# A change to a kernel

A Trainium2 kernel in raw Bass. Each change is traced through the code before it is run; then its result is given, and at the end why.

## The inputs

From the reference program:

~~~python
D_MODEL = 1024
BATCH = 1
SEQ = 512
DEPTH = 2
EPS = 1e-6
ROPE_THETA = 500000.0
Q_BLOCK = 128
D_FF = 2816
NEG_BIG = -1e30
FORCE_SCORE = 1e9
A_HEADS = 6
A_Q_RANK = 192
A_KV_RANK = 128
A_NOPE = 64
A_ROPE = 32
A_V = 64
B_HEADS = 6
B_KV_GROUPS = 2
B_HPG = B_HEADS // B_KV_GROUPS
B_DH = 64
B_ROT = B_DH // 4
CMP_LEN = 32
CMP_STRIDE = 16
SLC_LEN = 64
SLC_TOPN = 16
WINDOW = 512
C_HEADS = 4
C_DH = 32
C_ROT = C_DH // 4
MIX_WIDTH = A_HEADS * A_V + B_HEADS * B_DH + C_HEADS * 2 * C_DH
A_COLS = A_Q_RANK + A_KV_RANK + A_ROPE
B_COLS = B_HEADS * B_DH + 6 * B_KV_GROUPS * B_DH + 3 * B_HEADS
C_COLS = 3 * C_HEADS * 2 * C_DH
IN_COLS = A_COLS + B_COLS + C_COLS
DEPTH_2 = 1
D_MIX = D_MODEL
ATTN_HEAD_DIM = 64
ATTN_HEADS = (D_MIX // 2) // ATTN_HEAD_DIM
ATTN_WIDTH = ATTN_HEADS * ATTN_HEAD_DIM
DILATED_PATTERNS = ((128, 1), (512, 4), (2048, 16))
ALIBI_MAX_BIAS = 8.0
HGRN_KEY_DIM = 128
HGRN_VAL_DIM = 128
HGRN_HEADS = (D_MIX - ATTN_WIDTH) // HGRN_VAL_DIM
def setup_inputs(seed=0):
    out = dict(first_inputs(seed))
    for name, value in second_inputs(seed + 1).items():
        if name != "x":
            out[name + "_2"] = value
    return out
def setup_inputs(seed=0):
    import zlib
    import numpy as np
    out = dict(_drawn_inputs(seed))
    spreads = {}
    factors = {'ffn1_norm': 3.199,
     'mla_q_norm': 8.0,
     'mla_kv_norm': 5.676,
     'nsa_pe_k': 7.491,
     'diff_lk2': 2.71,
     'diff_sub_norm': 3.958,
     'ffn2_norm': 3.801,
     'norm1_w_2': 3.356,
     'attn_q_norm_w_2': 7.552,
     'attn_k_norm_w_2': 8.0,
     'hgrn_lb_fwd_2': 7.317,
     'hgrn_lb_bwd_2': 8.0,
     'hgrn_out_norm_w_2': 5.171,
     'norm2_w_2': 4.223}
    for name, (base, spread) in spreads.items():
        noise = np.random.default_rng([zlib.crc32(name.encode()), seed]).standard_normal(out[name].shape)
        drawn = base * np.exp(spread * noise) if base else spread * noise
        out[name] = jnp.asarray(drawn.astype(out[name].dtype))
    for name, factor in factors.items():
        out[name] = (out[name] * factor).astype(out[name].dtype)
    return out
~~~

## The kernel

This version passes the check below. Parts that the changes do not touch are left out, as marked.

~~~python
import math
import numpy as np
import concourse.bass as bass
from concourse import mybir
F32 = mybir.dt.float32
F32R = mybir.dt.float32r
BF16 = mybir.dt.bfloat16
I32 = mybir.dt.int32
ALU = mybir.AluOpType
ACT = mybir.ActivationFunctionType
AX = mybir.AxisListType
P = 128
D = 1024
T = 512
LAYERS = 2
KC = D // P
NT = T // P
D_FF = 2816
FFN_ITEMS = D_FF // P
EPS = 1e-6
THETA = 500000.0
NEG = -1e30
A_HEADS, A_QR, A_NOPE, A_ROPE = 6, 192, 64, 32
# ... lines 24 to 27 left out
CMP_LEN, CMP_STRIDE = 32, 16
N_CMP = (T - CMP_LEN) // CMP_STRIDE + 1
# ... lines 30 to 46 left out
MIX_ITEMS = 13
# ... lines 48 to 57 left out
COL_SUB = 96
# ... lines 59 to 63 left out
N_ROWS = ROW_OUT + H_DK + 32
C_ID, C_BLK, C_TRI = 0, 128, 256
# ... lines 66 to 81 left out
    for at, period, first, half in ((C_RA, P, 64, 16), (C_RB, 64, 0, 8), (C_RC, 32, 0, 4)):
# ... lines 83 to 87 left out
        last = np.arange(N_CMP) * CMP_STRIDE + CMP_LEN - 1
        c[:, C_CMP + i * N_CMP:C_CMP + (i + 1) * N_CMP] = np.where(last[None] <= (i * P + p)[:, None], 0, NEG)
    c[:, C_ROWM] = p >= CMP_LEN - 1
    for n, (period, first, rot) in enumerate(((P, 64, A_ROPE), (64, 0, B_ROT), (32, 0, C_ROT))):
# ... lines 92 to 97 left out
    mult = np.zeros(dist.shape)
# ... lines 99 to 109 left out
class Count:
    def __init__(self):
        self.at, self.own, self.reg, self.rate, self.mark = {}, {}, None, {}, {}
# ... lines 113 to 117 left out
    def next(self, sem, n=1, lag=0):
        self.at[sem.name] = self.at.get(sem.name, 0) + n
        return self.value(sem, self.at[sem.name] - lag)
    def skip(self, sem, n=1):
        self.at[sem.name] = self.at.get(sem.name, 0) + n
    def one(self, sem, n=1):
        self.own[sem.name] = self.own.get(sem.name, 0) + n
        return n
    def made(self, sem, lag=0):
        return self.value(sem, self.own.get(sem.name, 0) - lag)
# ... lines 128 to 137 left out
def program(nc, ffn_w, mix_w, second_w, moe_w, x_in, pos_in, cols_in, rows_in, const_in, const2_in, out):
# ... lines 139 to 154 left out
    rows = sb("rows", N_ROWS)
# ... lines 156 to 159 left out
    rms = sb("rms", T)
# ... lines 161 to 167 left out
    bank = [banks[:, b] for b in range(8)]
    def new(*names):
        made = [nc.alloc_semaphore(n) for n in names]
        return made if len(names) > 1 else made[0]
# ... lines 172 to 181 left out
    hid_ready, turned, gu_high = new("hid_ready", "turned", "gu_high")
    down_high_ready, x_high, x_split, cleared, rest_split, y_high, aff_copied = new("down_high_ready", "x_high", "x_split", "cleared", "rest_split", "y_high", "aff_copied")
    piece_high, piece_split = new("piece_high", "piece_split")
    prod_ready, taken_act, taken_dve = new("prod_ready", "taken_act", "taken_dve")
    rot_ready, cos_done, rope_done = new("rot_ready", "cos_done", "rope_done")
    fold_ready, fold_copied, fold_split = new("fold_ready", "fold_copied", "fold_split")
# ... lines 188 to 194 stand in the diff
    keys_ready, diag_mm, diag_put, head_mm, head_out = new("keys_ready", "diag_mm", "diag_put", "head_mm", "head_out")
    logit_ready, logit_max, logit_exp, aff_ready = new("logit_ready", "logit_max", "logit_exp", "aff_ready")
    affT_ready, slotT_ready, slot_ready = new("affT_ready", "slotT_ready", "slot_ready")
# ... lines 198 to 202 left out
    cst = lambda at, n=1, r=slice(0, P): const[r, at:at + n]
    ident = cst(C_ID, P)
    ident16, tri16 = mask16[:, 0:P], mask16[:, P:2 * P]
    cmp16 = lambda i: mask16[:, 2 * P + i * N_CMP:2 * P + (i + 1) * N_CMP]
    col = lambda at, r=slice(0, P): cols[r, at:at + 1]
# ... lines 208 to 210 left out
    QB, KB = chunks(9728, 3), chunks(11264, 4)
    VB = view(13312, NT * 256, a=NT)
    GATE = view(14336, NT * 18, a=NT)
    KCMP, VCMP, HID = view(14408, N_CMP), view(14440, 2 * 64, a=2), view(14568, 2 * N_CMP, a=2)
    QC, KCc = chunks(14640, 2), chunks(15664, 2)
    VC = view(16688, NT * 256, a=NT)
    assert 16688 + 1024 <= 18432
    LAM, CB = small[:, 0:4], small[:, 4:8]
# ... lines 219 to 222 left out
    MIXED_HI, MIXED_LO = h_lo, h_hi
# ... lines 224 to 232 left out
    TURN, VALUES = 3, 4
# ... lines 234 to 287 left out
        return dict(terms=terms, p0=p0, rows=rows_, n=n, dst=dst, scale=scale, need=need, free=free, add=add, piece=piece)
    FRESH_HI = rounded("fresh_hi", "mix", 14336, 4096).rearrange("p (b n) -> p b n", b=2)
    def piece(item, at, width, c0, n, jobs, fresh=2, turns=2):
        cut = lambda a: a[:, item % SLOTS, 0:KC * width].rearrange("p (k n) -> p k n", k=KC)[:, :, c0:c0 + n]
# ... lines 292 to 299 left out
    def feats(outs, v_hi=h_hi, v_lo=h_lo, add=False):
        return lambda hi, lo: [job([t for k in range(KC) for t in in_parts(hi[:, k, c:c + p0 + m], lo[:, k, c:c + p0 + m], v_hi[:, k, :], v_lo[:, k, :])],
                                   p0, m, T, dst, scale, add=add) for c, m, dst, p0, scale in outs]
# ... lines 303 to 311 left out
    def pieces(plan, width, item, at, fresh=2, turns=2):
# ... lines 313 to 333 left out
        r, at = [], 0
# ... lines 335 to 351 left out
    def project_out(b, hi=MIXED_HI, lo=MIXED_LO):
        r, at = [], 0
        for n, width in enumerate((384, 384, 256)):
            plan = [(c, min(256, width - c), feats([(P * j, P, x[:, 3 * n + c // P + j], 0, None) for j in range(min(2, (width - c) // P))],
                                                   hi, lo, add=True)) for c in range(0, width, 256)]
# ... lines 357 to 359 left out
    def project_second(b):
# ... lines 361 to 363 left out
        r, at = [], 0
        for n in range(11):
            if n < 6:
                plan = [(0, 256, toks(256, [tok[n][:, i] for i in range(NT)])), (256, 128, take(1))]
            else:
                plan = [(0, 256, take(2))] + ([(256, 128, take(1))] if n < 10 else [])
            r += pieces(plan, 384 if n < 10 else 256, b + n, at, turns=3)
# ... lines 371 to 407 stand in the diff
            for m in (2 * n, 2 * n + 1):
                s = slice(64 * (m % 2), 64 * (m % 2) + 64)
# ... lines 410 to 424 stand in the diff
        return [dict(src=[x[:, k] for k in range(KC)], dst=[h[:, k] for k in range(KC)], gain=[col(at + k) for k in range(KC)],
                     rows=[P] * KC, ones=ones, width=D)]
    def norm_final():
        return [dict(norm_x(COL_FINAL)[0], dst=[x[:, k] for k in range(KC)])]
    def norm_mla(l):
        a = COL_MLAQ + 2 * l
        return [dict(src=[CQ[:, 0], CQ[0:64, 1]], dst=[CQ[:, 0], CQ[0:64, 1]], gain=[col(a), col(a + 1, slice(0, 64))],
                     rows=[P, 64], ones=ones, width=A_QR),
# ... lines 433 to 462 left out
    per_layer = 2 * FFN_ITEMS + MIX_ITEMS
# ... lines 464 to 469 left out
    def release(sem_, n):
        counts[sem_.name] = counts.get(sem_.name, 0) + n
# ... lines 472 to 488 left out
    def _(sp):
# ... lines 490 to 497 left out
        def load_loop(n, src, trips):
            with sp.Fori(1, 1 + trips) as i:
                for r in range(SLOTS):
                    done, v = released[n + r]
                    each = released[n + r + 1][1] - v
                    sp.wait_ge(done, (i - 1) * (SLOTS * each) + v)
# ... lines 504 to 517 left out
        for r in range(SECOND_ITEMS):
            if r == 12:
                sp.wait_ge(attended, LAYERS + 1)
# ... lines 521 to 534 left out
        sp.wait_ge(down_used, LAYERS * 2 * FFN_ITEMS * KC + (N_EXPERTS // 2) * KC)
# ... lines 536 to 538 left out
    def _(pool):
# ... lines 540 to 549 left out
        def low_parts():
            for k in range(KC):
                pool.wait_ge(high_ready, c.next(high_ready))
                pool.tensor_tensor(h_lo[:, k], prob[:, k % 2], h_hi[:, k].bitcast(F32), ALU.subtract).then_inc(low_ready, 1)
        def gemm(jobs, parts):
            for n, q in enumerate([j["piece"] for j in jobs if j["piece"]]):
                if n == 1:
                    parts()
                pool.wait_ge(piece_high, c.next(piece_high))
                pool.tensor_tensor(q["lo"], q["raw"], q["hi"].bitcast(F32), ALU.subtract).then_inc(piece_split, 1)
        def transposed(raw, hi, lo):
# ... lines 561 to 569 stand in the diff
                    by = 2 * (a % 4) + e
                    pool.tensor_scalar(v, v, RDEN[:, by:by + 1], u["gate"][e][i] if u["gate"][e] else 1.0, ALU.mult, ALU.mult).then_inc(scaled_ready, 1)
        def mixed_parts():
            transposed(lambda q: h[:, q] if q < 4 else OT[:, q], lambda q: OT_HI[:, q], lambda q: OT_LO[:, q])
        def ffn(base, norm_stage=False):
            def up_low(n):
                w, s = ring[:, (base + n) % SLOTS, 0:2048], W_UP[:, n % 2]
                pool.wait_ge(w_high, c.next(w_high))
                pool.tensor_tensor(s[:, 1], w, s[:, 0].bitcast(F32), ALU.subtract).then_inc(up_split, 1)
            def down_low(n):
                w, s = ring[:, (base + n) % SLOTS, 2048:3072], W_DOWN[:, n % 2]
                pool.wait_ge(w_high, c.next(w_high))
                pool.tensor_tensor(s[:, 1], w, s[:, 0].bitcast(F32), ALU.subtract).then_inc(down_split, 1)
# ... lines 583 to 601 left out
        for l in range(LAYERS):
# ... lines 603 to 605 left out
            gemm(project_one(b + FFN_ITEMS), low_parts)
# ... lines 607 to 609 left out
            for m in range(A_HEADS):
                pool.tensor_copy(KA[64:96, m], KPE[64:96, 0])
# ... lines 612 to 618 stand in the diff
            ffn(b + FFN_ITEMS + MIX_ITEMS)
        pool.dma_start(table[:, 0:N_CONST2], const2_in).then_inc(second_in, 16)
        pool.wait_ge(second_in, 16)
# ... lines 622 to 628 stand in the diff
            for d in range(2):
                pool.wait_ge(scan_ready, c.next(scan_ready))
                pool.wait_ge(decay_ready, c.next(decay_ready, 0))
                pool.tensor_tensor(pair(DD[d][:, 0], NT), BC[d][:, :, P:P + 1].to_broadcast([P, NT, P]),
                                   cum(d), ALU.subtract).then_inc(diff_ready, 1)
        total_less_cum()
        for m in range(H_HEADS):
            pool.wait_ge(head_mm, c.next(head_mm, 1, lag=1))
            pool.memset(AT, 0.0).then_inc(keys_ready, 1)
            pool.tensor_tensor(KSUM, pair(K2[0][:, m], NT), pair(K2[1][:, m], NT), ALU.add).then_inc(keys_ready, 1)
            for n, w in enumerate(LEVELS):
                for d in range(2):
                    if n == 0:
                        pool.wait_ge(fac_ready, c.next(fac_ready))
                    pool.wait_ge(decay_ready, c.next(decay_ready, 1, lag=4))
                    v = cum(d).rearrange("p i (j w) -> p i j w", w=2 * w)
                    r = w if d else w - 1
                    pool.tensor_tensor(DD[d][:, n % 2].rearrange("p (i j w) -> p i j w", i=NT, w=2 * w), v,
                                       v[:, :, :, r:r + 1].to_broadcast([P, NT, 64 // w, 2 * w]), ALU.subtract).then_inc(diff_ready, 1)
# ... lines 648 to 661 left out
        def moe_step(n, last=False):
            if not last or n + 4 < 16:
# ... lines 664 to 667 left out
                pool.tensor_tensor(lo[:, 1024:POOL_COLS], w[:, 1024:POOL_COLS], hi[:, 1024:POOL_COLS], ALU.subtract).then_inc(up_split, 1)
# ... lines 669 to 679 left out
    def _(act):
# ... lines 681 to 684 left out
        def up_high(base, n):
            arrived(base + n)
            act.activation(W_UP[:, n % 2, 0], ring[:, (base + n) % SLOTS, 0:2048], ACT.Copy).then_inc(w_high, 1)
        def down_high(base, n):
            act.wait_ge(down_ready, c.next(down_ready, KC, lag=2 * KC))
            act.activation(W_DOWN[:, n % 2, 0], ring[:, (base + n) % SLOTS, 2048:3072], ACT.Copy).then_inc(w_high, 1)
        def norm(groups, split=False, after=None, splits=()):
            for g in groups:
# ... lines 693 to 701 left out
                act.activation(rms, rms, ACT.Sqrt).then_inc(rms_ready, 1)
            for k in range(KC if split else 0):
                act.wait_ge(normed, c.next(normed))
                act.activation(h_hi[:, k], prob[:, k % 2], ACT.Copy).then_inc(high_ready, 1)
# ... lines 706 to 709 left out
        def highs(jobs):
            todo = [j["piece"] for j in jobs if j["piece"]]
            def high():
                if todo:
# ... lines 714 to 717 left out
                    act.activation(q["hi"], q["raw"], ACT.Copy).then_inc(piece_high, 1)
# ... lines 719 to 733 left out
        def transposed(dst, high=None):
            for q in range(len(dst)):
# ... lines 736 to 739 left out
                act.activation(dst[q], src, ACT.Copy).then_inc(fold_copied, 1)
        def project_mixed(jobs):
            high = highs(jobs)
            high()
            for q in range(4):
                act.activation(OT_HI[:, q], h[:, q], ACT.Copy).then_inc(fold_copied, 1)
# ... lines 746 to 748 left out
        def ffn(base):
            def silu(n):
                act.wait_ge(gu_ready, c.next(gu_ready, lag=2))
# ... lines 752 to 764 left out
            for n in range(SLOTS * (FFN_TRIPS + 1), FFN_ITEMS):
                silu(n)
                if n + 2 < FFN_ITEMS:
# ... lines 768 to 779 stand in the diff
                        n, by = u["tiles"][e][i]["n"], 2 * (a % 4) + e
                        src = PROBS[:, a % 4, e, 0:n] if u["bias"] is not None else SCORES[a % 2][:, e, 0:n]
# ... lines 782 to 811 stand in the diff
        for n in range(3):
            for q in range(2):
# ... lines 814 to 816 left out
        for l in range(LAYERS):
# ... lines 818 to 832 left out
            act.activation(LAM[:, 0:2], LAM[:, 0:2], ACT.Exp).then_inc(for_dve, 1)
# ... lines 834 to 837 left out
            for part in range(2):
                for g in range(B_GROUPS):
                    s = slice(64 * g, 64 * g + 64)
                    act.wait_ge(cmp_bias, c.next(cmp_bias))
# ... lines 842 to 848 stand in the diff
            high()
            high()
# ... lines 851 to 853 left out
            c.skip(down_used, (FFN_ITEMS - 1) * KC)
        norm(norm_final(), after=down_used)
        jobs = project_second(base_second)
        high = highs(jobs)
        norm(norm_x(COL_N1), split=True, after=normed, splits=(high, high))
        gemm(jobs, high, ahead=True)
# ... lines 860 to 866 stand in the diff
        for d in range(2):
            act.activation(K2[d], Z[d], ACT.Sigmoid, scale=-1.0).then_inc(step_act, c.one(step_act))
# ... lines 869 to 886 left out
        for m in range(H_HEADS):
            for n, w in enumerate(LEVELS):
                for d in range(2):
# ... lines 890 to 892 left out
                    act.wait_ge(lvl_ready, c.next(lvl_ready, 1, lag=4))
# ... lines 894 to 896 left out
                if n == 0:
                    for d in range(2):
                        act.wait_ge(off_ready, c.next(off_ready))
                        act.activation(AO[d][:, 0:3].rearrange("p i n -> p (i n)"), bank[4 * d][:, 0:384], ACT.Copy)
                        act.activation(AO[d][:, 3:6].rearrange("p i n -> p (i n)"), bank[4 * d + 1][:, 0:384],
                                       ACT.Copy).then_inc(off_copied, 1)
# ... lines 903 to 905 left out
            act.activation(OH[:, :, P * m:P * m + P], bank[7].rearrange("p (i n) -> p i n", i=NT),
                           ACT.Copy).then_inc(head_out, 1)
# ... lines 908 to 911 left out
        norm(norm_x(COL_N2), after=taken_dve)
# ... lines 913 to 923 left out
        def tokens_high(e, slot):
            act.activation(XP[e][:, 0], XIN[:, :, slot], ACT.Copy).then_inc(x_high, 1)
        def moe_gate_high(n):
            act.wait_ge(moe_in[n % MOE_SLOTS], c.next(moe_in[n % MOE_SLOTS], 16))
            act.activation(MOE_UP_HI[:, n % 2, 0:1024], MOE_SLOT[n % MOE_SLOTS][:, 0:1024], ACT.Copy).then_inc(w_high, 1)
        def moe_up_high(n):
            act.activation(MOE_UP_HI[:, n % 2, 1024:2048], MOE_SLOT[n % MOE_SLOTS][:, 1024:2048], ACT.Copy).then_inc(w_high, 1)
# ... lines 931 to 935 left out
        def moe_step(n, i, first=False, last=False):
# ... lines 937 to 974 left out
    def _(pe):
        c = Count()
        mm = nc.tensor.matmul
# ... lines 978 to 991 left out
        def gemm(jobs, split=True, parts=None):
            for n, j in enumerate(jobs):
# ... lines 994 to 999 left out
                if split:
                    taken = (taken_act, taken_dve)[n % 2]
                    pe.wait_ge(taken, c.next(taken, 1, lag=2))
                else:
                    pe.wait_ge(taken_dve, c.next(taken_dve, 1, lag=4))
# ... lines 1005 to 1010 left out
        def transposed(src, of=range(KC)):
            c.skip(fold_copied, KC - len(of))
            for q in of:
                pe.wait_ge(fold_copied, c.next(fold_copied, 1, lag=2))
# ... lines 1015 to 1017 left out
        def ropes(list_):
            for n, (X, R, cos, sin) in enumerate(list_):
                pe.wait_ge(rope_done, c.next(rope_done, 1, lag=4))
                p0, r = X.start_partition(), X.shape[0]
                mm(bank[n % 4][p0:p0 + r, :], R, X, start=True, stop=True).then_inc(rot_ready, 1)
        def ffn(base):
# ... lines 1024 to 1036 left out
            def down(n):
# ... lines 1038 to 1040 left out
                for q in range(KC):
                    pe.wait_ge(down_used, c.next(down_used, 1, lag=4))
                    mm(bank[4 + q % 4], w[:, 0, P * q:P * q + P], g[:, 1], start=True, stop=False)
                    mm(bank[4 + q % 4], w[:, 0, P * q:P * q + P], g[:, 0], start=False, stop=False)
                    mm(bank[4 + q % 4], w[:, 1, P * q:P * q + P], g[:, 0], start=False, stop=True).then_inc(down_ready, 1)
# ... lines 1046 to 1053 left out
                    down(r)
                c.looped(FFN_TRIPS)
            for n in range(SLOTS * (FFN_TRIPS + 1), FFN_ITEMS):
# ... lines 1057 to 1068 stand in the diff
                    pe.wait_ge(probs_ready, max(exps + 2 * (a - 1), 0))
                sides = [t[i] for t in u["tiles"]]
                n, o = sides[0]["n"], SCORES[a % 2]
                wide = 256 if sides[0]["q"].shape[0] <= 64 else T
                for c0 in range(0, n, wide):
                    for e, t in enumerate(sides):
                        c1 = min(c0 + wide, n)
                        last = mm(o[:, e, c0:c1], t["q"], t["k"][:, c0:c1], start=c0 == 0, stop=True, skip_group_check=True)
                for e, t in enumerate(sides):
                    if t["mask"] is not None:
                        m, at = t["mask"]
                        last = mm(o[:, e, at:at + m.shape[1]], ident16, m, start=False, stop=True, skip_group_check=True)
# ... lines 1081 to 1087 stand in the diff
                        last = nc.tensor.transpose(bank[2 + e][0:t["rows"], P * j:P * j + P],
# ... lines 1089 to 1119 stand in the diff
            ffn(b)
            b += FFN_ITEMS
            norm(norm_x(COL_MIX + 8 * l), into=bank[0])
# ... lines 1123 to 1145 left out
            for g in range(B_GROUPS):
                s = slice(64 * g, 64 * g + 64)
                mm(bank[4][s, 64:64 + N_CMP], w[0][s, 2048:2112], HID[s, 0], start=True, stop=True)
# ... lines 1149 to 1155 stand in the diff
            norm(norm_x(COL_FFN2 + 8 * l))
            ffn(b + MIX_ITEMS)
        norm(norm_final(), into=bank[0])
        norm(norm_x(COL_N1))
        gemm(project_second(base_second), parts=low_ready)
        meet(pe, c, "pe")
# ... lines 1162 to 1168 stand in the diff
        for m in range(H_HEADS):
            for d in range(2):
                pe.wait_ge(qk_ready, c.next(qk_ready))
                pe.wait_ge(off_copied, c.next(off_copied, 0))
                pe.wait_ge(lvl_put, c.next(lvl_put, 0))
                for n, (I, J) in enumerate(PAIRS[d]):
# ... lines 1175 to 1177 left out
            for n, w in enumerate(LEVELS):
                for d in range(2):
# ... lines 1180 to 1182 left out
                    pe.wait_ge(lvl_put, c.next(lvl_put, 1, lag=4))
# ... lines 1184 to 1193 left out
            pe.wait_ge(head_out, c.next(head_out, 1, lag=1))
# ... lines 1195 to 1240 left out
        def moe_step(n, i, first=False, last=False):
            j = n + 2
            if not last or j < 16:
# ... lines 1244 to 1251 left out
                for k in range(KC):
                    mm(o, xs[:, 1, k], hi[:, k], start=k == 0, stop=False)
                    mm(o, xs[:, 0, k], hi[:, k], start=False, stop=False)
                    done = mm(o, xs[:, 0, k], lo[:, k], start=False, stop=k == KC - 1)
# ... lines 1256 to 1263 left out
            if n >= 0:
# ... lines 1265 to 1268 left out
                for s in range(2):
# ... lines 1270 to 1272 left out
                    done = mm(bank[3 + s], g[:, 0], lo[:, w], start=False, stop=n == 15)
# ... lines 1274 to 1286 left out
    def _(dve):
        c = Count()
        V = nc.vector
# ... lines 1290 to 1312 left out
        def norm(groups, split=False, sums=bank[7]):
            for g in groups:
                dve.wait_ge(sq_used, c.next(sq_used, len(g["src"])))
                dve.wait_ge(normed, c.made(normed))
                V.tensor_scalar(rms, sums, 1.0 / g["width"], EPS, ALU.mult, ALU.add).then_inc(ms_ready, 1)
                dve.wait_ge(rms_ready, c.next(rms_ready))
                step(V.reciprocal(rms, rms))
                for k, (s, o, gain, r) in enumerate(zip(g["src"], g["dst"], g["gain"], g["rows"])):
                    if split:
                        o = prob[:, k % 2]
                        dve.wait_ge(low_ready, c.next(low_ready, lag=2))
                    V.scalar_tensor_tensor(o, s, gain, rms[0:r, :], ALU.mult, ALU.mult).then_inc(normed, c.one(normed))
# ... lines 1325 to 1338 left out
        def ropes(list_):
            for n, (X, R, cos, sin) in enumerate(list_):
# ... lines 1341 to 1345 left out
                V.tensor_tensor(X, X, t, ALU.add).then_inc(rope_done, c.one(rope_done))
        def hidden_parts(n):
# ... lines 1348 to 1351 left out
            V.tensor_tensor(g[:, 1], GU[:, n % 2], g[:, 0].bitcast(F32), ALU.subtract).then_inc(gu_ready, c.one(gu_ready))
        def add_down(scale):
            for q in range(KC):
                dve.wait_ge(down_ready, c.next(down_ready))
                dve.wait_ge(down_used, c.made(down_used, lag=KC - 1))
                V.scalar_tensor_tensor(x[:, q], bank[4 + q % 4], scale, x[:, q], ALU.mult, ALU.add).then_inc(down_used, c.one(down_used))
        def ffn():
# ... lines 1359 to 1366 left out
                for r in range(SLOTS):
                    both(r)
                c.looped(FFN_TRIPS)
# ... lines 1370 to 1380 stand in the diff
                    if i == 0:
                        for e in range(2):
                            step(V.scalar_tensor_tensor(HB[:, e], table[:, C2_DIST:C2_DIST + 896], -(2.0 ** -(u["bias"] + e + 1)),
                                                        table[:, C2_MULT:C2_MULT + 896], ALU.mult, ALU.add))
                    at = 384 - P * i
                    dve.wait_ge(pT_ready, max(turns + 2 * (a - 3), 0))
# ... lines 1387 to 1389 left out
                    step(V.scalar_tensor_tensor(src[:, 1], SCORES[a % 2][:, 1], E_DH ** -0.5, HB[:, 1, at:at + T], ALU.mult, ALU.add))
                else:
                    dve.wait_ge(scores_ready, c.next(scores_ready))
                V.tensor_reduce(NM[:, 2 * (a % 2):2 * (a % 2) + 2], src, AX.X, ALU.max, negate=True).then_inc(max_ready, 1)
            def reciprocal(a):
                dve.wait_ge(probs_ready, c.next(probs_ready, 2))
# ... lines 1396 to 1444 stand in the diff
            step(V.tensor_tensor(sqv.rearrange("p (i m n) -> p i m n", i=NT, m=heads), v, v, ALU.mult))
            step(V.tensor_reduce(MS16, sqv.rearrange("p (a n) -> p a n", n=n), AX.X, ALU.add))
            V.tensor_scalar(MS16, MS16, 1.0 / n, EPS, ALU.mult, ALU.add).then_inc(for_act, 1)
# ... lines 1448 to 1457 left out
        for l in range(LAYERS):
            lam_init = 0.8 - 0.6 * math.exp(-0.3 * l)
# ... lines 1460 to 1468 left out
            V.tensor_reduce(LAM[:, 0:2], lp.rearrange("p (a n) -> p a n", a=2), AX.X, ALU.add).then_inc(for_act, 1)
# ... lines 1470 to 1484 left out
                    V.tensor_copy(CB[s, part:part + 1], bank[4 + 2 * part + g][s, 32:33]).then_inc(cmp_bias, 1)
            dve.wait_ge(cmp_ready, c.next(cmp_ready))
            V.tensor_copy(KCMP, bank[4][:, 64:64 + N_CMP])
# ... lines 1488 to 1494 stand in the diff
            ffn()
        norm(norm_final(), sums=bank[0])
        norm(norm_x(COL_N1), split=True)
        gemm(project_second(0))
# ... lines 1499 to 1505 stand in the diff
        step(V.tensor_scalar(LBT, LBT, 1.0, None, ALU.add))
        step(V.reciprocal(LB, LBT))
        step(V.tensor_scalar(OMLB, LB, -1.0, 1.0, ALU.mult, ALU.add))
# ... lines 1509 to 1524 left out
        for m in range(H_HEADS):
# ... lines 1526 to 1538 left out
            def product(n, d):
# ... lines 1540 to 1542 left out
                left, right = (q, k[d]) if d else (k[d], q)
                V.tensor_tensor(o[0], halves(left, w)[0], e[0], ALU.mult)
                V.tensor_tensor(o[1], halves(right, w)[1], e[1], ALU.mult).then_inc(lvl_ready, 1)
            def put(n, d):
# ... lines 1547 to 1549 left out
                mask = table[:, at:at + 64].bitcast(I32).rearrange("p (j w) -> p j w", w=w)
# ... lines 1551 to 1629 left out
        def moe_step(n, i, first=False, last=False):
# ... lines 1631 to 1670 left out
def kernel(**inputs):
# ... lines 1672 to 1709 left out
        mixes.append(items([tiled(v) for v in parts] + [mla] + phi + by_columns(wo)))
# ... lines 1711 to 1726 left out
    for l in range(LAYERS):
        cols[:, COL_SUB + l] = np.tile(a["diff_sub_norm"][l], 2)
# ... lines 1729 to 1751 left out
~~~

## The check

Each version is built for the chip and then run in the instruction-level simulator with its race detector on. The run must end, and the outputs must be finite and agree with the reference within bounds. A version can fail by a data race, a semaphore race, a deadlock, NaN or inf, wrong values, a read of memory that it has not written, or a refusal by the build. The simulator fills memory that was never written with NaN and refuses most reads of bytes that still belong to an earlier tile.

## Change 1, to the kernel above

~~~diff
--- before.py
+++ after.py
@@ -188,7 +188,8 @@
     cmp_ready, cmp_bias, cmp_hid = new("cmp_ready", "cmp_bias", "cmp_hid")
     scores_ready, max_ready, probs_ready = new("scores_ready", "max_ready", "probs_ready")
     den_ready, scaled_ready, pT_ready, pT_copied = new("den_ready", "scaled_ready", "pT_ready", "pT_copied")
-    pv_ready, o_high, o_done, attended = new("pv_ready", "o_high", "o_done", "attended")
+    pv_ready, o_high, attended = new("pv_ready", "o_high", "attended")
+    o_done = new("o_done0", "o_done1")
     o_raw, o_squared, o_sums, o_mean, o_root, o_normed = new("o_raw", "o_squared", "o_sums", "o_mean", "o_root", "o_normed")
     scan_ready, fac_ready, qk_ready, off_ready, off_copied = new("scan_ready", "fac_ready", "qk_ready", "off_ready", "off_copied")
     diff_ready, decay_ready, lvl_ready, lvl_mm, lvl_put = new("diff_ready", "decay_ready", "lvl_ready", "lvl_mm", "lvl_put")
@@ -371,37 +372,45 @@
             at += len(plan)
         return r
     def two(sides, to, first=True, last=True, gate=(None, None), bias=None):
-        return dict(tiles=[t for t, _ in sides], vs=[v for _, v in sides], to=to, first=first, last=last, gate=gate, bias=bias, at=0)
-    def in_order(pairs):
+        return dict(tiles=[t for t, _ in sides], vs=[v for _, v in sides], to=to, first=first, last=last, gate=gate, bias=bias)
+    def one_by_one(pairs):
         at = -1
         for u in pairs:
             at += u["first"]
-            u["at"] = at
-        return pairs
+            u["bank"], u["turn"] = at % 2, at // 2
+        return [(u, i) for u in pairs for i in range(NT)]
+    def side_by_side(left, right):
+        for n, stream in enumerate((left, right)):
+            turn = -1
+            for u in stream:
+                turn += u["first"]
+                u["bank"], u["turn"] = n, turn
+        steps = [[(u, i) for u in stream for i in range(NT)] for stream in (left, right)]
+        return [st for two_ in zip(*steps) for st in two_]
     def causal(q, k, v):
         return [dict(q=q[:, i * P:(i + 1) * P], k=k[:, 0:(i + 1) * P], n=(i + 1) * P, mask=(tri16, i * P),
                      blocks=i + 1, rows=P) for i in range(NT)], [v(j) for j in range(NT)]
-    def mixer_pairs():
-        r = []
+    def mixer_steps():
+        r, side, rest = [], [], []
         for n in range(C_HEADS // 2):
             for comp in range(2):
                 sides = []
                 for m in (2 * n, 2 * n + 1):
                     s = slice(64 * (m % 2) + 32 * comp, 64 * (m % 2) + 32 * comp + 32)
                     sides.append(causal(QC[s, n], KCc[s, n], lambda j, m=m: VC[:, j, 64 * m:64 * m + 64]))
-                r.append(two(sides, 6 + n, comp == 0, comp == 1, ([LAM[:, 3:4]] * NT,) * 2 if comp else (None, None)))
+                side.append(two(sides, 6 + n, comp == 0, comp == 1, ([LAM[:, 3:4]] * NT,) * 2 if comp else (None, None)))
         for j in range(B_HPG):
             gates = lambda w: [[GATE[:, i, 3 * (g * B_HPG + j) + w:3 * (g * B_HPG + j) + w + 1] for i in range(NT)] for g in range(B_GROUPS)]
             half = [slice(64 * g, 64 * g + 64) for g in range(B_GROUPS)]
-            r.append(two([([dict(q=QB[s, j, i * P:(i + 1) * P], k=KCMP[s, :], n=N_CMP, mask=(cmp16(i), 0), blocks=1, rows=N_CMP)
+            rest.append(two([([dict(q=QB[s, j, i * P:(i + 1) * P], k=KCMP[s, :], n=N_CMP, mask=(cmp16(i), 0), blocks=1, rows=N_CMP)
                             for i in range(NT)], [VCMP[0:N_CMP, g, :]]) for g, s in enumerate(half)], 3 + j, True, False, gates(0)))
             for w in (1, 2):
-                r.append(two([causal(QB[s, j], KB[s, 1 + w], lambda t, g=g, w=w: VB[:, t, 128 * (w - 1) + 64 * g:128 * (w - 1) + 64 * g + 64])
+                rest.append(two([causal(QB[s, j], KB[s, 1 + w], lambda t, g=g, w=w: VB[:, t, 128 * (w - 1) + 64 * g:128 * (w - 1) + 64 * g + 64])
                               for g, s in enumerate(half)], 3 + j, False, w == 2, gates(w)))
         for n in range(A_HEADS // 2):
             r.append(two([causal(QA[0:96, m], KA[0:96, m], lambda j, m=m: VA[:, j, 64 * m:64 * m + 64]) for m in (2 * n, 2 * n + 1)], n))
-        return in_order(r)
-    def dilated_pairs():
+        return side_by_side(r[1:] + rest[0:3] + rest[3:6], side[0:2] + r[0:1] + side[2:4] + rest[6:9])
+    def dilated_steps():
         r = []
         for n in range(E_HEADS // 2):
             sides = []
@@ -410,15 +419,17 @@
                 sides.append(([dict(q=QD[s, n, i * P:(i + 1) * P], k=KD[s, n], n=T, mask=None, blocks=NT, rows=P) for i in range(NT)],
                               [VD[:, j, 64 * m:64 * m + 64] for j in range(NT)]))
             r.append(two(sides, n, bias=2 * n))
-        return in_order(r)
+        return one_by_one(r)
     def turned_keys(slot):
         return ring[:, slot % SLOTS, :].rearrange("p (b e n) -> p b e n", b=3, e=2)
-    def pairs_done(pairs, a, lag):
+    def pairs_done(steps, a, lag):
         n = a - lag - VALUES
-        done = n >= 0 and n % NT == NT - 1 and n // NT < len(pairs)
-        return pairs[n // NT] if done and pairs[n // NT]["last"] else None
-    def normed_pairs(pairs, a, lag):
-        u = pairs_done(pairs, a, lag)
+        if n < 0 or n >= len(steps):
+            return None
+        u, i = steps[n]
+        return u if u["last"] and i == NT - 1 else None
+    def normed_pairs(steps, a, lag):
+        u = pairs_done(steps, a, lag)
         return u if u is not None and u["to"] >= 6 else None
     HB = view(16384, 2 * 896, a=2)
     def norm_x(at):
@@ -561,9 +572,8 @@
             for q in range(KC):
                 pool.wait_ge(fold_copied, c.next(fold_copied))
                 pool.tensor_tensor(lo(q), raw(q), hi(q).bitcast(F32), ALU.subtract).then_inc(fold_split, 1)
-        def attention(pairs):
-            for a in range(NT * len(pairs)):
-                u, i = pairs[a // NT], a % NT
+        def attention(steps):
+            for a, (u, i) in enumerate(steps):
                 pool.wait_ge(den_ready, c.next(den_ready))
                 for e in range(2):
                     v = PROBS[:, a % 4, e, 0:u["tiles"][e][i]["n"]]
@@ -612,7 +622,7 @@
             meet(pool, c, "pool")
             ropes(ropes_mla())
             meet(pool, c, "pool")
-            attention(mixer_pairs())
+            attention(mixer_steps())
             meet(pool, c, "pool")
             gemm(project_out(b + FFN_ITEMS + 10), lambda: None)
             ffn(b + FFN_ITEMS + MIX_ITEMS, norm_stage=True)
@@ -622,7 +632,7 @@
         gemm(project_second(base_second), low_parts)
         meet(pool, c, "pool")
         meet(pool, c, "pool")
-        attention(dilated_pairs())
+        attention(dilated_steps())
         for stage in ("attention", "gates"):
             meet(pool, c, "pool")
         def total_less_cum():
@@ -768,12 +778,11 @@
                     up_high(base, n + 2)
                 if n + 1 < FFN_ITEMS:
                     down_high(base, n + 1)
-        def attention(pairs, PT):
-            steps = NT * len(pairs)
+        def attention(steps, PT):
             turns, sums = c.at.get(pT_ready.name, 0), c.at.get(pv_ready.name, 0)
-            for a in range(steps + VALUES + 9):
-                if a < steps:
-                    u, i = pairs[a // NT], a % NT
+            for a in range(len(steps) + VALUES + 9):
+                if a < len(steps):
+                    u, i = steps[a]
                     act.wait_ge(max_ready, c.next(max_ready))
                     act.wait_ge(pT_ready, max(turns + 2 * (a - 3), 0))
                     for e in range(2):
@@ -782,30 +791,30 @@
                         act.activation(PROBS[:, a % 4, e, 0:n], src, ACT.Exp, bias=NM[:, 2 * (a % 2) + e:2 * (a % 2) + e + 1],
                                        accum_out=DEN[:, by:by + 1]).then_inc(probs_ready, 1)
                 t = a - TURN
-                if 0 <= t < steps and pairs[t // NT]["bias"] is not None:
+                if 0 <= t < len(steps) and steps[t][0]["bias"] is not None:
                     act.wait_ge(pT_ready, turns + 2 * t + 2)
                     act.wait_ge(pv_ready, max(sums + t - 2, 0))
                     act.activation(PT[:, t % 3], banks[:, 2:4], ACT.Copy).then_inc(pT_copied, 1)
-                u = pairs_done(pairs, a, 1)
+                u = pairs_done(steps, a, 1)
                 if u:
-                    act.wait_ge(pv_ready, sums + NT * (pairs.index(u) + 1))
-                    o = bank[4 + u["at"] % 2]
+                    act.wait_ge(pv_ready, sums + a - VALUES)
+                    o = bank[4 + u["bank"]]
                     if u["bias"] is not None:
-                        act.activation(h[:, u["to"]], o, ACT.Copy).then_inc(o_done, 1)
+                        act.activation(h[:, u["to"]], o, ACT.Copy).then_inc(o_done[u["bank"]], 1)
                     elif u["to"] >= 6:
                         act.wait_ge(o_raw, c.next(o_raw))
                         act.activation(QC[:, u["to"] - 6], KCc[:, u["to"] - 6], ACT.Square).then_inc(o_squared, 1)
                     else:
                         act.activation(MIXED_HI[:, u["to"]], o, ACT.Copy).then_inc(o_high, 1)
-                if normed_pairs(pairs, a, 5):
+                if normed_pairs(steps, a, 5):
                     act.wait_ge(o_mean, c.next(o_mean))
                     act.activation(rms, rms, ACT.Sqrt).then_inc(o_root, 1)
-                u = normed_pairs(pairs, a, 7)
+                u = normed_pairs(steps, a, 7)
                 if u:
                     act.wait_ge(o_normed, c.next(o_normed))
                     act.activation(MIXED_HI[:, u["to"]], KCc[:, u["to"] - 6], ACT.Copy).then_inc(o_high, 1)
-            c.skip(pT_ready, 2 * steps)
-            c.skip(pv_ready, steps)
+            c.skip(pT_ready, 2 * len(steps))
+            c.skip(pv_ready, len(steps))
         def root(v):
             act.wait_ge(for_act, c.next(for_act))
             act.activation(v, v, ACT.Sqrt).then_inc(for_dve, 1)
@@ -842,7 +851,7 @@
                     act.activation(HID[s, part], bank[4 + 2 * part + g][s, 0:N_CMP], ACT.Silu,
                                    bias=CB[s, part:part + 1]).then_inc(cmp_hid, 1)
             meet(act, c, "act")
-            attention(mixer_pairs(), turned_keys(b + 13))
+            attention(mixer_steps(), turned_keys(b + 13))
             meet(act, c, "act")
             jobs = project_out(b + 10)
             high = highs(jobs)
@@ -860,7 +869,7 @@
         meet(act, c, "act")
         norm(norm_heads())
         meet(act, c, "act")
-        attention(dilated_pairs(), turned_keys(2))
+        attention(dilated_steps(), turned_keys(2))
         meet(act, c, "act")
         act.wait_ge(for_act, c.next(for_act))
         act.activation(LBT, LBT, ACT.Exp).then_inc(for_dve, 1)
@@ -1057,12 +1066,11 @@
                 if n + 1 < FFN_ITEMS:
                     up(n + 1)
                 down(n)
-        def attention(pairs, PT):
-            steps = NT * len(pairs)
-            exps, maxima, freed = (c.at.get(v.name, 0) for v in (probs_ready, max_ready, o_done))
+        def attention(steps, PT):
+            exps, maxima, *freed = (c.at.get(v.name, 0) for v in (probs_ready, max_ready, *o_done))
             copies = c.at.get(pT_copied.name, 0)
             def scores(a):
-                u, i = pairs[a // NT], a % NT
+                u, i = steps[a]
                 if u["bias"] is not None:
                     pe.wait_ge(max_ready, max(maxima + a - 1, 0))
                 else:
@@ -1081,7 +1089,7 @@
                 last.then_inc(scores_ready, 1)
             def turn(a):
                 for e in range(2):
-                    t = pairs[a // NT]["tiles"][e][a % NT]
+                    t = steps[a][0]["tiles"][e][steps[a][1]]
                     pe.wait_ge(pT_copied, copies + a)
                     pe.wait_ge(scaled_ready, c.next(scaled_ready))
                     for j in range(t["blocks"]):
@@ -1089,31 +1097,32 @@
                                                    PROBS[:, a % 4, e, P * j:P * j + t["rows"]], ident)
                     last.then_inc(pT_ready, 1)
             def values(a):
-                u, i = pairs[a // NT], a % NT
-                t, o = u["tiles"][0][i], bank[4 + u["at"] % 2]
+                u, i = steps[a]
+                t, o = u["tiles"][0][i], bank[4 + u["bank"]]
                 pe.wait_ge(pT_copied, copies + a + 1)
                 if u["first"] and i == 0:
-                    pe.wait_ge(o_done, max(freed + u["at"] - 1, 0))
+                    pe.wait_ge(o_done[u["bank"]], freed[u["bank"]] + u["turn"])
                 for j in range(t["blocks"]):
                     for e in range(2):
                         last = mm(o[64 * e:64 * e + 64, P * i:P * i + P], u["vs"][e][j], PT[0:t["rows"], a % 3, e, P * j:P * j + P],
                                   start=u["first"] and i == 0 and j == 0, stop=True, skip_group_check=True)
                 last.then_inc(pv_ready, 1)
-            for a in range(steps + VALUES + 9):
-                if a < steps:
+            for a in range(len(steps) + VALUES + 9):
+                if a < len(steps):
                     scores(a)
-                if 0 <= a - TURN < steps:
+                if 0 <= a - TURN < len(steps):
                     turn(a - TURN)
-                if 0 <= a - VALUES < steps:
+                if 0 <= a - VALUES < len(steps):
                     values(a - VALUES)
-                u = normed_pairs(pairs, a, 3)
+                u = normed_pairs(steps, a, 3)
                 if u:
                     pe.wait_ge(o_squared, c.next(o_squared))
-                    mm(bank[4 + u["at"] % 2], cst(C_BLK, P), QC[:, u["to"] - 6], start=True, stop=True).then_inc(o_sums, 1)
-            c.skip(probs_ready, 2 * steps)
-            c.skip(max_ready, steps)
-            c.skip(pT_copied, steps)
-            c.skip(o_done, 1 + pairs[-1]["at"])
+                    mm(bank[4 + u["bank"]], cst(C_BLK, P), QC[:, u["to"] - 6], start=True, stop=True).then_inc(o_sums, 1)
+            c.skip(probs_ready, 2 * len(steps))
+            c.skip(max_ready, len(steps))
+            c.skip(pT_copied, len(steps))
+            for n in range(2):
+                c.skip(o_done[n], sum(u["last"] and i == 0 and u["bank"] == n for u, i in steps))
         for l in range(LAYERS):
             b = l * per_layer
             norm(norm_x(COL_FFN1 + 8 * l), into=bank[0])
@@ -1149,7 +1158,7 @@
                 last = mm(bank[5 + g][0:N_CMP, 64:128], HID[s, 1], w[1][s, 2048:2112], start=True, stop=True)
             last.then_inc(cmp_ready, 1)
             meet(pe, c, "pe")
-            attention(mixer_pairs(), turned_keys(b + 13))
+            attention(mixer_steps(), turned_keys(b + 13))
             pe.drain().then_inc(attended, 1)
             meet(pe, c, "pe")
             gemm(project_out(b + 10), split=False)
@@ -1162,7 +1171,7 @@
         norm(norm_heads())
         keep_warm(8)
         meet(pe, c, "pe")
-        attention(dilated_pairs(), turned_keys(2))
+        attention(dilated_steps(), turned_keys(2))
         pe.drain().then_inc(attended, 1)
         meet(pe, c, "pe")
         meet(pe, c, "pe")
@@ -1370,11 +1379,10 @@
             for n in range(SLOTS * (FFN_TRIPS + 1), FFN_ITEMS - 1):
                 both(n)
             add_down(0.5)
-        def attention(pairs, PT, factor=1.0, gain=None):
-            steps = NT * len(pairs)
+        def attention(steps, PT, factor=1.0, gain=None):
             sums, turns = c.at.get(pv_ready.name, 0), c.at.get(pT_ready.name, 0)
             def maximum(a):
-                u, i = pairs[a // NT], a % NT
+                u, i = steps[a]
                 n = u["tiles"][0][i]["n"]
                 src = SCORES[a % 2][:, :, 0:n]
                 if u["bias"] is not None:
@@ -1396,49 +1404,48 @@
                 both = slice(2 * (a % 4), 2 * (a % 4) + 2)
                 V.reciprocal(RDEN[:, both], DEN[:, both]).then_inc(den_ready, 1)
             def copied(a):
-                t = pairs[a // NT]["tiles"][0][a % NT]
-                if pairs[a // NT]["bias"] is not None:
+                t = steps[a][0]["tiles"][0][steps[a][1]]
+                if steps[a][0]["bias"] is not None:
                     return
                 dve.wait_ge(pT_ready, turns + 2 * a + 2)
                 dve.wait_ge(pv_ready, max(sums + a - 2, 0))
                 V.tensor_copy(PT[0:t["rows"], a % 3, :, 0:P * t["blocks"]], banks[0:t["rows"], 2:4, 0:P * t["blocks"]]).then_inc(pT_copied, 1)
-            def result(u):
-                o = bank[4 + u["at"] % 2]
+            def result(u, a):
+                o = bank[4 + u["bank"]]
                 if u["bias"] is not None:
                     return
                 if u["to"] >= 6:
-                    dve.wait_ge(pv_ready, sums + NT * (pairs.index(u) + 1))
+                    dve.wait_ge(pv_ready, sums + a - VALUES)
                     V.tensor_copy(KCc[:, u["to"] - 6], o).then_inc(o_raw, 1)
                 else:
                     dve.wait_ge(o_high, c.next(o_high))
-                    V.tensor_tensor(MIXED_LO[:, u["to"]], o, MIXED_HI[:, u["to"]].bitcast(F32), ALU.subtract).then_inc(o_done, 1)
-            for a in range(steps + VALUES + 9):
-                if a < steps:
+                    V.tensor_tensor(MIXED_LO[:, u["to"]], o, MIXED_HI[:, u["to"]].bitcast(F32), ALU.subtract).then_inc(o_done[u["bank"]], 1)
+            for a in range(len(steps) + VALUES + 9):
+                if a < len(steps):
                     maximum(a)
-                if 0 <= a - 1 < steps:
+                if 0 <= a - 1 < len(steps):
                     reciprocal(a - 1)
-                if 0 <= a - TURN < steps:
+                if 0 <= a - TURN < len(steps):
                     copied(a - TURN)
-                u = pairs_done(pairs, a, 1)
+                u = pairs_done(steps, a, 1)
                 if u:
-                    result(u)
-                u = normed_pairs(pairs, a, 4)
+                    result(u, a)
+                u = normed_pairs(steps, a, 4)
                 if u:
                     dve.wait_ge(o_sums, c.next(o_sums))
-                    V.tensor_scalar(rms, bank[4 + u["at"] % 2], 1.0 / (64 * factor ** 2), EPS / factor ** 2, ALU.mult, ALU.add).then_inc(o_mean, 1)
-                    c.skip(o_done)
-                u = normed_pairs(pairs, a, 6)
+                    V.tensor_scalar(rms, bank[4 + u["bank"]], 1.0 / (64 * factor ** 2), EPS / factor ** 2, ALU.mult, ALU.add).then_inc(o_mean, 1)
+                u = normed_pairs(steps, a, 6)
                 if u:
                     dve.wait_ge(o_root, c.next(o_root))
                     step(V.reciprocal(rms, rms))
                     raw = KCc[:, u["to"] - 6]
                     V.scalar_tensor_tensor(raw, raw, gain, rms, ALU.mult, ALU.mult).then_inc(o_normed, 1)
-                u = normed_pairs(pairs, a, 8)
+                u = normed_pairs(steps, a, 8)
                 if u:
                     dve.wait_ge(o_high, c.next(o_high))
-                    V.tensor_tensor(MIXED_LO[:, u["to"]], KCc[:, u["to"] - 6], MIXED_HI[:, u["to"]].bitcast(F32), ALU.subtract).then_inc(o_done, 1)
-            c.skip(pT_ready, 2 * steps)
-            c.skip(pv_ready, steps)
+                    V.tensor_tensor(MIXED_LO[:, u["to"]], KCc[:, u["to"] - 6], MIXED_HI[:, u["to"]].bitcast(F32), ALU.subtract).then_inc(o_done[u["bank"]], 1)
+            c.skip(pT_ready, 2 * len(steps))
+            c.skip(pv_ready, len(steps))
         def head_norm(col0, heads, n, gain, factor, gate=None):
             v = OH[:, :, col0:col0 + heads * n].rearrange("p i (m n) -> p i m n", m=heads)
             sqv = SUBSQ[:, 0:NT * heads * n]
@@ -1488,7 +1495,7 @@
             for g in range(B_GROUPS):
                 V.tensor_copy(VCMP[0:N_CMP, g], bank[5 + g][0:N_CMP, 64:128])
             meet(dve, c, "dve")
-            attention(mixer_pairs(), turned_keys(l * per_layer + FFN_ITEMS + 13), 1.0 - lam_init, col(COL_SUB + l))
+            attention(mixer_steps(), turned_keys(l * per_layer + FFN_ITEMS + 13), 1.0 - lam_init, col(COL_SUB + l))
             meet(dve, c, "dve")
             gemm(project_out(0), split=False)
             norm(norm_x(COL_FFN2 + 8 * l), split=True)
@@ -1499,7 +1506,7 @@
         meet(dve, c, "dve")
         norm(norm_heads())
         meet(dve, c, "dve")
-        attention(dilated_pairs(), turned_keys(2))
+        attention(dilated_steps(), turned_keys(2))
         meet(dve, c, "dve")
         V.tensor_tensor(LBT, cols[:, COL_LB + 8:COL_LB + 16], cols[:, COL_LB:COL_LB + 8], ALU.subtract).then_inc(for_act, 1)
         dve.wait_ge(for_dve, c.next(for_dve))
~~~

### Trace

1. The hunks, in diff order.
 - `o_done` becomes two semaphores, `o_done0` and `o_done1`.
 - `two` drops `at`. `in_order` becomes `one_by_one`, which sets `bank`, `turn` and a step list. `side_by_side` is new and zips two streams.
 - `mixer_pairs` becomes `mixer_steps`, with lists `r`, `side`, `rest`. `dilated_pairs` becomes `dilated_steps`.
 - `pairs_done` and `normed_pairs` index steps.
 - Pool `attention` enumerates steps.
 - ACT `attention`: the `pv_ready` target becomes `sums + a - VALUES`, the bank is `4 + u["bank"]`, and `o_done[u["bank"]]` is incremented.
 - PE `attention`: `values` waits on `o_done[u["bank"]]` for `freed + turn`. The sums matmul uses `bank[4 + u["bank"]]`, and the skips are per bank.
 - DVE `attention`: `result(u, a)`, per-bank increments, and `c.skip(o_done)` removed.
 - The call sites are renamed.

2. Semaphore creation. `o_done = new("o_done0", "o_done1")` returns a list of two because `len(names) > 1`. PE unpacks `exps, maxima, *freed` from four values, so `freed` is a two-element list. Both forms are legal Python, and indexing by `u["bank"]` in {0, 1} stays in range.

3. Stream lengths, since `zip` would drop a tail.
 - `side` has 2×2 = 4 pairs, `rest` has 3×3 = 9 and `r` has 3.
 - Left is `r[1:] + rest[0:3] + rest[3:6]` = 2+3+3 = 8 pairs. Right is `side[0:2] + r[0:1] + side[2:4] + rest[6:9]` = 2+1+2+3 = 8 pairs.
 - With NT = 4 that is 32 steps each, 64 in all. Every old pair appears once and nothing is lost. Left step k is index 2k; right step k is index 2k+1.

4. Accumulation in the output banks. Could two open groups share a bank and clear each other's bits? Left uses only bank 4 and right only bank 5. Inside a bank one group ends before the next `start=` matmul. The two `e` halves write partitions 0-63 and 64-127, which are separate quadrants. The Trainium skill's PSUM page says a `first_mm` clears one bank over the written quadrants, so interleaving between banks 4 and 5 clears nothing of the other stream. This suspicion closes.

5. The new `pv_ready` target. `pairs_done(steps, a, 1)` picks n = a-5. The sum after `values(n)` is `sums + n + 1` = `sums + a - 4`, and VALUES = 4. For a = 20, n = 15, the target is 16, reached by `values(15)`. Correct.

6. The dilated list. `at % 2` and `at // 2` give the turn per bank: at = 0, 1, 2, 3 gives (0,0), (1,0), (0,1), (1,1). Entering with `freed`, at = 2 waits for one completion on `o_done0`, which ACT posts for at = 0 through its `bias` branch. The skips count each `last` pair at `i == 0` once per bank, matching the increments.

7. Turns in the mixer's right stream.
 - `side[0]` has first=True, so turn 0; `side[1]` has first=False and last=True, to = 6, turn 0.
 - `r[0]` has first=True, so turn 1. `side[2]` opens turn 2, with `side[3]` last, and `rest[6]` opens turn 3.
 - In left, ordinary pairs follow one another: `r[1]` turn 0, `r[2]` turn 1, and so on.

8. Left stream at its first handover. `r[1]` ends at k = 3, n = 6. ACT and DVE finish it in their iteration a = 11 through `o_high` and `o_done[0]`. `r[2]` starts at k = 4, index 8, so `values(8)` is in PE iteration 12 and waits `o_done0 >= 1`. ACT and DVE need `pv_ready` for `values(6)`, from PE iteration 10, plus earlier scores and transposes, which PE issued through iteration 12. The wait can be met.

9. Right stream at its first handover, where the finished pair has `to >= 6` and takes the long normalising route.
 - `side[1]` ends at k = 7, n = 15. `r[0]` starts at k = 8, index 17, so `values(17)` runs in PE iteration 17 + 4 = 21.
 - There PE meets `pe.wait_ge(o_done[u["bank"]], freed[u["bank"]] + u["turn"])`. In layer 0 that is `o_done1 >= 1`.

10. Who posts `o_done1` first? `result` for `u["to"] >= 6` increments only `o_raw`. The increment of `o_done[u["bank"]]` comes under `normed_pairs(steps, a, 8)`, a = 15 + 8 + 4 = 27 on DVE, after `o_high`. Backwards along the chain:
 - `o_high` from ACT at a = 26 (lag 7 + 15 + 4) needs `o_normed`.
 - `o_normed` from DVE at a = 25 needs `o_root`.
 - `o_root` from ACT at a = 24 needs `o_mean`.
 - `o_mean` from DVE at a = 23 needs `o_sums`.
 - `o_sums` comes from the PE matmul under `normed_pairs(steps, a, 3)`, a = 15 + 3 + 4 = 22.

11. Does PE reach iteration 22 before waiting? Its loop body is `scores(a)`, `turn(a - TURN)`, `values(a - VALUES)`, then the sums matmul. `values(17)` belongs to iteration 21, and the sums matmul to iteration 22, later in the same queue. PE waits for `o_done1`, whose only path runs through PE's own later instruction. The Trainium skill's TensorE page says matmuls start and complete in program order, with only the weight load pulled ahead, so the later sums matmul cannot overtake the wait.

12. Could another increment satisfy the wait? `o_done1` is incremented only for pairs with `bank` 1. Before `side[1]` finishes, no right pair has `last`. In layer 0 `freed[1]` is 0 and no earlier attention has run. Left pairs post to `o_done0`. Nothing else meets it.

13. Other engines confirm the stall. DVE at iteration 22 calls `maximum(22)`, which waits `scores_ready` from PE iteration 22; ACT at 22 waits `max_ready`; Pool waits for `den_ready`. Even the chain's DVE steps at 23 to 27 sit behind further scores that PE has not issued.

14. The passing order, for contrast. The first C group ended at n = 7 with `o_done` due at iteration 19, and the next use of its bank began at step 16, PE iteration 20. The second ended at n = 15, due at 27, with its bank reused at step 28, iteration 32. Those gaps exceed the long route; here the gap is two steps.

15. Forecast. The count arithmetic, the banks and the stream lengths hold. The handover after `side[1]` is a cycle on every schedule: PE waits on `o_done1` in iteration 21 for a result that requires its iteration 22 matmul. It occurs in layer 0, before any output. No race or wrong value shown is met first, so a deadlock is expected.

Verdict before the run: it deadlocks (chance of passing: 2 in 100).

### Result

The version deadlocked.

~~~text
DeadlockException: Deadlock detected!
simulate(): machine quiescent with 39 timeline(s) still parked — deadlock:
  core 0 I-178: parked on SemWait { wait: SyncWait { sync_type: semaphore, id: 173, ant_name: Some("attended"), wait_mode: sem_ge_imm, wait_value: Some(1), wait_reg: None }, receive_overhead_ns: 0 }
  core 0 I-19427: parked on SemWait { wait: SyncWait { sync_type: semaphore, id: 164, ant_name: Some("scores_ready"), wait_mode: sem_ge_imm, wait_value: Some(23), wait_reg: None }, receive_overhead_ns: 7 }
  core 0 I-2584: parked on SemWait { wait: SyncWait { sync_type: semaphore, id: 165, ant_name: Some("max_ready"), wait_mode: sem_ge_imm, wait_value: Some(23), wait_reg: None }, receive_overhead_ns: 4 }
  core 0 I-7472: parked on SemWait { wait: SyncWait { sync_type: semaphore, id: 175, ant_name: Some("o_done1"), wait_mode: sem_ge_imm, wait_value: Some(1), wait_reg: None }, receive_overhead_ns: 29 }
[cut]
~~~

## Why change 1 failed

Another version passed the same check. Against the failing version:

~~~diff
--- before.py
+++ after.py
@@ -379,14 +379,14 @@
             at += u["first"]
             u["bank"], u["turn"] = at % 2, at // 2
         return [(u, i) for u in pairs for i in range(NT)]
-    def side_by_side(left, right):
+    def side_by_side(left, right, turns):
         for n, stream in enumerate((left, right)):
             turn = -1
             for u in stream:
                 turn += u["first"]
                 u["bank"], u["turn"] = n, turn
-        steps = [[(u, i) for u in stream for i in range(NT)] for stream in (left, right)]
-        return [st for two_ in zip(*steps) for st in two_]
+        streams = [iter([(u, i) for u in stream for i in range(NT)]) for stream in (left, right)]
+        return [next(streams[s]) for taken in turns for n in range(max(taken)) for s in range(2) if n < taken[s]]
     def causal(q, k, v):
         return [dict(q=q[:, i * P:(i + 1) * P], k=k[:, 0:(i + 1) * P], n=(i + 1) * P, mask=(tri16, i * P),
                      blocks=i + 1, rows=P) for i in range(NT)], [v(j) for j in range(NT)]
@@ -409,7 +409,8 @@
                               for g, s in enumerate(half)], 3 + j, False, w == 2, gates(w)))
         for n in range(A_HEADS // 2):
             r.append(two([causal(QA[0:96, m], KA[0:96, m], lambda j, m=m: VA[:, j, 64 * m:64 * m + 64]) for m in (2 * n, 2 * n + 1)], n))
-        return side_by_side(r[1:] + rest[0:3] + rest[3:6], side[0:2] + r[0:1] + side[2:4] + rest[6:9])
+        left, right = r[1:] + rest[0:6] + r[0:1], side + rest[6:9]
+        return side_by_side(left, right, [(8, 8), (8, 0), (8, 8), (12, 0), (0, 12)])
     def dilated_steps():
         r = []
         for n in range(E_HEADS // 2):
~~~

Layer 0's mixer attention closes a cycle inside PE's own queue. `side_by_side` alternates the streams, so right step k has index 2k+1. `side[1]`, which has `to` 6, ends at index 15. `r[0]` opens the same bank at index 17, so in iteration 21 `values(17)` waits for `freed[u["bank"]] + u["turn"]` = 1 on `o_done1`.

For `to >= 6` that increment comes only under `normed_pairs(steps, a, 8)`, in DVE's iteration 27. It follows `o_normed`, `o_root`, `o_mean` and `o_sums`. `o_sums` needs PE's own matmul under `normed_pairs(steps, a, 3)`, in iteration 22, behind the wait.

The message agrees: one wait is for `o_done1` 1. PE had issued 22 scores, so two others want a 23rd, `scores_ready` and `max_ready` (likely DVE and ACT). `attended` is likely the loader's.

The old order reused bank 4 at step 16, after a group that ended at 7: sums in iteration 14, release in 19, wait in 20.

The repair's `left, right` and `turns` lists cure it: `side[2]` opens at index 25 (wait in iteration 29, release in 27), and `rest[6]` at 52 (wait in 56, release in 51).

The rule comes from the code, plus the Trainium skill's TensorE page: matmuls run in program order. A chip would therefore hang too (not run).

The trace in hindsight. The forecast was right. Steps 9 to 11 decided it: wait in iteration 21, sums matmul in 22; both recount correctly. Step 4 is false in "Inside a bank one group ends before the next `start=` matmul": it leaves out the sums matmul, which also has `start=True` on `bank[4 + u["bank"]]`. In queue order `r[0]`'s group runs from `values(17)` to `values(23)`, and that matmul, in iteration 22, falls inside it. The run stops before it matters, and the repair puts sums matmuls (22 and 46) before the next groups in that bank. The result settles steps 12 and 13: nothing else met `o_done1`, and no engine passed the 23rd score. The same cycle would recur at `rest[6]` (index 41, after `side[3]` ends at 39).

To carry over. When a change reorders interleaved accumulation groups, compare, per reused bank, the iteration in which the in-order engine waits for release with the iterations in which that same engine issues work the release depends on.
